# A change to a kernel

A Trainium2 kernel in raw Bass. Each change is traced through the code before it is run; then its result is given, and at the end why.

## The inputs

From the reference program:

~~~python
D_MODEL = 1024
BATCH = 1
SEQ = 512
DEPTH = 4
DEC_BATCH = 8
DEC_SEQ = 1
PAST_LEN = 256
PAGE_SIZE = 128
N_MIXERS = 3
POOL_WINDOWS = (2, 4, 8, 16)
N_POOL_GROUPS = len(POOL_WINDOWS)
POOL_GROUP = D_MODEL // N_POOL_GROUPS
POOL_HIST = max(POOL_WINDOWS) - 1
CONV_WIDTH = 31
CONV_HIST = CONV_WIDTH - 1
N_HEADS = 8
HEAD_DIM = D_MODEL // N_HEADS
QK_DIM = HEAD_DIM // 2
D_FF = -(-8 * D_MODEL // (3 * 256)) * 256
QBLOCK = 128
NORM_EPS = 1e-6
MASK_VALUE = -1e30
N_POOL_LAYERS = len(range(0, DEPTH, N_MIXERS))
N_CONV_LAYERS = len(range(1, DEPTH, N_MIXERS))
N_ATTN_LAYERS = len(range(2, DEPTH, N_MIXERS))
kernel_name = "pool_conv_diffattn_hybrid_step"
~~~

The reference program's inputs, by name, type and shape:

~~~text
x_prompt: float32 [1, 512, 1024]
x_sample: float32 [8, 1, 1024]
state_pool: float32 [2, 8, 15, 1024]
state_conv: float32 [1, 8, 30, 1024]
cache_k: float32 [1, 20, 128, 8, 2, 64]
cache_v: float32 [1, 20, 128, 8, 128]
page_table: int32 [8, 2]
norm_mix: float32 [4, 1024]
norm_ffn: float32 [4, 1024]
pool_w: float32 [2, 4, 256, 256]
pool_scale: float32 [2, 1024]
conv_w_in: float32 [1, 1024, 2048]
conv_b_in: float32 [1, 2048]
conv_dw: float32 [1, 31, 1024]
conv_dw_b: float32 [1, 1024]
conv_ln_g: float32 [1, 1024]
conv_ln_b: float32 [1, 1024]
conv_w_out: float32 [1, 1024, 1024]
conv_b_out: float32 [1, 1024]
attn_w_qkv: float32 [1, 1024, 3072]
attn_q_norm: float32 [1, 64]
attn_k_norm: float32 [1, 64]
attn_lq1: float32 [1, 64]
attn_lk1: float32 [1, 64]
attn_lq2: float32 [1, 64]
attn_lk2: float32 [1, 64]
attn_subln: float32 [1, 128]
attn_w_o: float32 [1, 1024, 1024]
ffn_w_gate: float32 [4, 1024, 2816]
ffn_w_up: float32 [4, 1024, 2816]
ffn_w_down: float32 [4, 2816, 1024]
~~~

## The kernel

This version passes the check below. Parts that the changes do not touch are left out, as marked.

~~~python
import math
from contextlib import ExitStack
import numpy as np
import concourse.bass as bass
from concourse import mybir
F32 = mybir.dt.float32
F32R = mybir.dt.float32r
I32 = mybir.dt.int32
ALU = mybir.AluOpType
ACT = mybir.ActivationFunctionType
AX = mybir.AxisListType
P = 128
# ... lines 13 to 15 left out
T = SEQ + DEC
# ... lines 17 to 31 left out
ITEMS, LOADS, DOWN, DOWN_M = [], [], [], []
# ... lines 33 to 51 left out
PAIRS = _j
# ... lines 53 to 94 left out
    for layer in range(4):
# ... lines 96 to 146 left out
def trunk_step(nc, x_prompt, x_sample, state_pool, state_conv, cache_k, cache_v, page_table,
# ... lines 148 to 154 left out
    with ctx:
        place = [16512]
        def fixed(name, shape, dt=F32):
            t = nc.alloc_sbuf_tensor_at(name, shape, dt, offset=place[0])
            place[0] += (4 * int(np.prod(shape[1:])) + 31) // 32 * 32
            return t
        def overlay(start):
            at = [start]
            def take(name, shape, dt=F32):
                t = nc.alloc_sbuf_tensor_at(name, shape, dt, offset=at[0])
# ... lines 165 to 180 left out
        const = fixed("const", [P, N_CONST])
        vec = fixed("vec", [P, 379])
        avg = fixed("avg", [P, P])
        eps = fixed("eps", [P, 1])
        neg_lam = fixed("neg_lam", [P, 1])
        sub_gain = fixed("sub_gain", [P, 1])
        ks, vs = (fixed(n, [P, P]) for n in ("ks", "vs"))
        half_sign = fixed("half_sign", [P, 1])
        tok = fixed("tok", [P, 16])
        lam_tmp = fixed("lam_tmp", [P, QK + 4])
        stage_at = place[0]
        stage = fixed("stage", [P, D])
        temps_at = place[0]
        take = overlay(temps_at)
        g_buf = take("g_buf", [P, 2, T])
        sg_buf = take("sg_buf", [P, 2, T])
        u_buf = take("u_buf", [P, T])
        h_buf = take("h_buf", [P, 2, T])
        arena_at = take.end
        take = overlay(arena_at)
        h_hi = take("h_hi", [P, FH, T], F32R)
        h_lo_at = take.end
        h_lo = take("h_lo", [P, FH, T], F32R)
        xn0 = take("xn0", [P, KT, HALF])
        xn0_hi = take("xn0_hi", [P, KT, HALF], F32R)
        xt_at = take.end
        xt = take("xt", [P, 3, 4, HALF])
        xt_hi = take("xt_hi", [P, 3, 4, HALF], F32R)
        block0 = take("block0", [P, 2, 512], F32R)
        xn0_lo = nc.alloc_sbuf_tensor_at("xn0_lo", [P, KT, HALF], F32R, offset=xt_at - 2 * 4 * KT * HALF)
# ... lines 211 to 216 stand in the diff
        assert take.end <= h_lo_at + 4 * FH * T
        take = overlay(xin_at)
        late_hi = take("late_hi", [P, 2, 4, HALF], F32R)
        late_lo = take("late_lo", [P, 2, 4, HALF], F32R)
        block1 = take("block1", [P, 2, 512], F32R)
        block2 = take("block2", [P, 2, 512], F32R)
        plain_hi = take("plain_hi", [P, 4, HALF], F32R)
        plain_lo = take("plain_lo", [P, 4, HALF], F32R)
        assert take.end <= rstd_at
        take = overlay(stage_at)
        w_sum = take("w_sum", [P, 4, 512])
        first = take("first", [P, HALF])
        begun = take("begun", [P, 3, HALF])
        with_t2, silu2 = begun[:, 0, :], begun[:, 1:3, :].rearrange("p h c -> p (h c)")
        with_t3, with_t1 = (take(n, [P, HALF]) for n in ("with_t3", "with_t1"))
        gate_n = nc.alloc_sbuf_tensor_at("gate_n", [P, T], F32, offset=stage_at + 4 * 4 * 512)
        up2, h2 = (take(n, [P, T]) for n in ("up2", "h2"))
        assert take.end <= arena_at
        assert arena_end <= nc.sbuf_usable_end
        assert 4 * 4 * D <= arena_at - stage_at
        ident = const[:, C_ID:C_ID + P]
        blk = const[:, C_BLK:C_BLK + P]
        take = overlay(arena_at)
        mix_hi = take("mix_hi", [P, KT, T], F32R)
        mix_lo = take("mix_lo", [P, KT, T], F32R)
        mixer_at = take.end
        take = overlay(mixer_at)
        band_s = take("band_s", [P, 4, 4, BAND])
        gain_rows = take("gain_rows", [P, D])
        smp_diag = take("smp_diag", [DEC, DEC])
# ... lines 247 to 256 left out
        ss_junk = nc.alloc_sbuf_tensor_at("ss_junk", [P, 5, D], F32, offset=arena_at)
        low_at = xin_at + KT * T * 4
        x_turned = nc.alloc_sbuf_tensor_at("x_turned", [P, 4, D], F32, offset=stage_at)
        band_l, hist_l, xs_l, rows_l = (
            nc.alloc_sbuf_tensor_at(name, shape, F32, offset=low_at + 2 * i * T * 4)
# ... lines 262 to 271 left out
        x_out = nc.alloc_sbuf_tensor_at("x_out", [P, 4, T], F32, offset=temps_at)
        prod_s = nc.alloc_sbuf_tensor_at("prod_s", [P, KT // 2, DEC, TAPS], F32, offset=temps_at + 5 * 4 * T)
        assert KT // 2 * DEC * TAPS <= 2 * T
        taps_t = nc.alloc_sbuf_tensor_at("taps_t", [P, SHIFTS, ROUNDS, KT // 2], F32, offset=temps_at + 4 * 4 * T)
        taps_z = nc.alloc_sbuf_tensor_at("taps_z", [P, 4, ROUNDS, KT // 2], F32, offset=temps_at + 4 * 4 * T + 512)
        take = overlay(arena_at)
# ... lines 278 to 289 left out
        assert take.end <= arena_at
# ... lines 291 to 328 left out
        q_cols = nc.alloc_sbuf_tensor_at("q_cols", [P, 2, 4, HEADS, 2 * HEADS], F32, offset=stage_at)
        assert take.end <= rstd_at
        take = overlay(arena_at)
# ... lines 332 to 338 left out
        y_sb = nc.alloc_sbuf_tensor_at("y_sb", [P, KT, SEQ + P], F32, offset=xin_at)
# ... lines 340 to 344 left out
        def sem(name):
            return ctx.enter_context(nc.semaphore(name))
# ... lines 347 to 377 left out
        nsq_ready, nrm_ready, nrm_ln, nrm_exp = sem("nsq_ready"), sem("nrm_ready"), sem("nrm_ln"), sem("nrm_exp")
        qkn_ready, t_ready, t_taken = sem("qkn_ready"), sem("t_ready"), sem("t_taken")
        qk_ready, s_taken, max_ready, exp_done, a_ready, at_ready, at_taken, pv_done = (
            sem(n) for n in ("qk_ready", "s_taken", "max_ready", "exp_done", "a_ready", "at_ready", "at_taken", "pv_done"))
        bias_ready, o_taken, osq_done, oss_done, saved_s = (
            sem(n) for n in ("bias_ready", "o_taken", "osq_done", "oss_done", "saved_s"))
        rows_stored = [sem(f"rows_stored{s}") for s in range(2)]
        kpage_in = [sem(f"kpage_in{s}") for s in range(DEC)]
        vpage_in = [sem(f"vpage_in{s}") for s in range(DEC)]
        keys_turned, keys_act, keys_dve, keys_scored, dec_zeroed, factors_ok, weighted = (
            sem(n) for n in ("keys_turned", "keys_act", "keys_dve", "keys_scored", "dec_zeroed", "factors_ok", "weighted"))
        s_rows_full, dec_max_ok, dec_exp_ok, select_ok, a_dec_full, a_cols_ok = (
            sem(n) for n in ("s_rows_full", "dec_max_ok", "dec_exp_ok", "select_ok", "a_dec_full", "a_cols_ok"))
        rows_s_full, rows_s_taken, os_in_ok, os_sq_ok, os_scaled, os_back = (
            sem(n) for n in ("rows_s_full", "rows_s_taken", "os_in_ok", "os_sq_ok", "os_scaled", "os_back"))
        roots_in, roots_ok, o_scaled, o_back, lam_sums, lam_exps = (
            sem(n) for n in ("roots_in", "roots_ok", "o_scaled", "o_back", "lam_sums", "lam_exps"))
        block = ctx.enter_context(nc.Block())
        blk_hi, blk_lo, blk_done = sem("blk_hi"), sem("blk_lo"), sem("blk_done")
        w_summed, x_scaled, x_summed = sem("w_summed"), sem("x_scaled"), sem("x_summed")
        xs_hi_ok, xs_lo_ok = sem("xs_hi_ok"), sem("xs_lo_ok")
        first_ok, joined = sem("first_ok"), sem("joined")
        XS = ((xn0, xn0_hi, xn0_lo, slice(0, 4)), (xn0, xn0_hi, xn0_lo, slice(4, 8)), (xt, xt_hi, xt_lo, 1),
              (xt, xt_hi, xt_lo, 2), (xt, xt_hi, xt_lo, 0))
        XS = [(own[:, k], hi[:, k], lo[:, k]) for own, hi, lo, k in XS]
        XS += [(xt3[:], late_hi[:, 0], late_lo[:, 0]), (xn1[:, 4:8], late_hi[:, 1], late_lo[:, 1]), (xn1[:, 0:4], plain_hi[:], plain_lo[:])]
        X_SUMMED = (0, 0, 2, 4, 1, 3, 0, 0)
        X_READ = (1, 3, 3, 4, 2, 3, 0, 0)
        X_PLAIN = ((0, 1), (7, 6))
# ... lines 407 to 413 stand in the diff
            if b == 5:
                return raw[:, (q + 1).slot(4), 512:1024]
            return w_sum[:, W_SUM[b], :]
        def smp_bank(q):
            return acc[:, 1, :] if q else bank7[:]
        def halves(t):
            return t.rearrange("p (h c) -> p h c", h=2)
        TP = {"start": 0, "conv": 12, "pool1": 18, "end": 34}
        @block.sync
        def _(sp):
            def into_raw(slot, src, cols):
                sp.dma_start(raw[:, slot, 0:cols].rearrange("p (k c) -> p k c", c=src.shape[-1]), src).then_inc(landed[slot], 16)
            def load(n, src, cols=1024):
                if n.start >= 4:
                    sp.wait_ge(split_lo, n.start - 3)
                into_raw(raw_of(n).slot(4), src, cols)
            def tiles(w, k0, k1, col):
                return w[k0 * P:k1 * P, col].rearrange("(k p) c -> p k c", p=P)
            def load_pool(q):
                for u in range(2):
                    load(At(UNIT[f"pool{q}"] + u), pool_w[q, 2 * u:2 * u + 2].rearrange("g (k p) c -> p (g k) c", p=P))
            def load_ffn(layer):
                base = UNIT[f"ffn{layer}"]
                base_load = raw_of(At(base)).start
                def gate_up(g, f):
                    return tiles((ffn_w_gate, ffn_w_up)[g][layer], 0, KT, slice(f * P, (f + 1) * P))
                def down_tile(half, d):
                    k0, k1 = ((0, 6), (6, FH))[d % 2]
                    return tiles(ffn_w_down[layer], FH * half + k0, FH * half + k1, slice(d // 2 * P, (d // 2 + 1) * P))
# ... lines 443 to 445 left out
                for l, (kind, n, g) in enumerate(LOADS):
# ... lines 447 to 450 left out
                    else:
                        sp.wait_ge(blk_lo, 7 * (PAIRS * layer + n4 + 1))
# ... lines 453 to 535 left out
            sp.wait_ge(blk_done, 7 * 3 * PAIRS)
# ... lines 537 to 549 left out
        @block.tensor
        def _(pe):
# ... lines 552 to 562 left out
            def unit(n, m, hi, lo, k0=0, k1=KT, kn_=KT, before=None):
# ... lines 564 to 566 left out
                for k in range(k0, k1):
                    if before is not None:
                        before(k)
                    last = tile_products(m, k - k0, n.slot(2), hi[:, k, :], lo[:, k, :], k == 0, k == kn_ - 1)
# ... lines 571 to 684 left out
                group(2)
                if q == 0:
                    start_vecs(10, 1, 9)
                    start_vecs(11, 2, 10)
                group(3)
            def keep_warm(to, src):
                pe.matmul(to, ident, src, start=True, stop=True)
            def start_vecs(n, t, taken):
                pe.wait_ge(vecs_in[t > 0], 16 * VEC_LOADS[t > 0])
                pe.wait_ge(tp_taken, taken)
                rows_n = (P, P, 123)[t]
                pe.transpose(bank[n == 11][:, 0:rows_n], vec_rows[0:rows_n, t, :], ident[0:rows_n, 0:rows_n]).then_inc(tp_full, 1)
            def start_tile(n, k, to, taken):
                if taken:
                    pe.wait_ge(tp_taken, taken)
                for b in range(4):
                    pe.wait_ge(rows_in[b], 16)
                    last = pe.transpose(to[:, b * P:(b + 1) * P], x_rows[:, b, k * P:(k + 1) * P], ident)
                last.then_inc(tp_full, 1)
            def tails(b, src, col, n, part):
                if b >= 2:
                    pe.wait_ge(tp_taken, b - 1)
                for k in range(4):
                    last = pe.transpose(bank[b % 2][0:n, k * P:(k + 1) * P], src[:, 4 * part + k, col:col + n], ident)
                last.then_inc(tp_full, 1)
            def ffn(layer):
                u, m0, r = UNIT[f"ffn{layer}"], TILE[f"ffn{layer}"], 2 * layer + 1
                first_unit(At(u), At(m0), r, XIN[r])
                for j in range(1, 2 * PLAIN):
                    unit(At(u + j), At(m0 + j), xin_hi, xin_lo)
# ... lines 715 to 721 stand in the diff
                        for t, (w, v) in enumerate(((hi, x_hi), (hi, x_lo), (lo, x_hi))):
                            last = pe.matmul(BLOCK_BANK[b], w[:, cols], v[:, k, :], start=k + t == 0, stop=k == 3 and t == 2)
                    last.then_inc(blk_done, 1)
# ... lines 725 to 742 stand in the diff
                    for g in range(2):
                        pe.wait_ge(split_lo, u + n + g + 1)
                        s = (u + n + g) % 2
                        for k in range(KT):
                            for h in range(2):
                                _, x_hi, x_lo = XS[X_PLAIN[h][k // 4]]
                                for t, (w, v) in enumerate(((w_hi[s], x_hi), (w_hi[s], x_lo), (w_lo[s], x_hi))):
                                    last = pe.matmul(acc[:, 2 * g + h, 0:HALF], w[:, k * P:(k + 1) * P], v[:, k % 4, :],
                                                     start=k + t == 0, stop=k == KT - 1 and t == 2)
                        last.then_inc(units_done, 1)
                def down(half, i):
                    for c in range(4):
                        d, m = at(u + DOWN[half] + 2 * c, 8, i), at(m0 + DOWN_M[half] + c, 4, i)
                        for j, (k0, k1) in enumerate(((0, 6), (6, FH))):
                            def before(k):
                                pe.wait_ge(h_lo_ok, FT * layer + FH * half + k + 1)
                            unit(d + j, m, h_hi, h_lo, k0, k1, FH, before if c == 0 else None)
                            if half and layer >= 2 and j == 0 and i + c:
                                turn_tile(layer, m0, 4 * i + c - 1)
                tiles_done, plain_f = m0 + 2 * PLAIN, None
                for half in range(2):
                    for kind, n, m, f in ITEMS[half]:
                        if kind == "S":
                            J = PAIRS * layer + n + 1
                            seven_blocks(J - 1, tiles_done, plain_f)
                        else:
                            plain_pair(n, J)
                            tiles_done, plain_f = m0 + m + 2, f + 1
                    tiles_done, plain_f = m0 + DOWN_M[half] + KT, None
                    pe.wait_ge(joined, 5 * J - 3)
# ... lines 773 to 1106 left out
        @block.scalar
        def _(act):
# ... lines 1109 to 1113 left out
            def split(n, cols=1024):
# ... lines 1115 to 1118 left out
                act.activation(w_hi[n.slot(2)][:, 0:cols], raw[:, q.slot(4), 0:cols], ACT.Copy).then_inc(split_hi, 1)
# ... lines 1120 to 1123 left out
            def updated(r, tile0, m, c, gain):
                act.wait_ge(evacuated, (m + (tile0 + 1)).v)
                squares(r, m, c)
                if gain is not None:
                    g = vec[:, gain + m.start:gain + m.start + 1] if m.i is None else vec[:, bass.ds((m + gain).v, 1)]
                    act.activation(tile_of(xin_hi, m), tile_of(x, m), ACT.Copy, scale=g).then_inc(xin_hi_ok, 1)
# ... lines 1130 to 1133 left out
            def take_batch(b, dst, src):
                act.wait_ge(tp_full, b + 1)
                act.activation(dst, src, ACT.Copy).then_inc(tp_taken, 1)
            def pool(q):
# ... lines 1138 to 1140 left out
                def high(m):
                    act.wait_ge(band_full, 8 * q + m + 1)
                    act.activation(mix_hi[:, m, 0:SEQ], pair[:, m % 2, :], ACT.Copy, scale=vec[:, gain + m:gain + m + 1])\
                       .then_inc(mix_hi_ok, 1)
# ... lines 1145 to 1148 left out
                def high_next(m):
                    act.wait_ge(evacuated, TILE[f"pool{q}"] + m + 1)
                    g = V_FFN + 24 * q + m
                    act.activation(xin_hi[:, m, :], x[:, m, :], ACT.Copy, scale=vec[:, g:g + 1]).then_inc(xin_hi_ok, 1)
# ... lines 1153 to 1173 left out
                act.activation(band_s[:, 0, :, 16:BAND], main[:, :, 16:BAND], ACT.Copy, scale=tok[:, RSTD:RSTD + 1])
                act.activation(band_s[:, 0, :, 0:16], band[:, B_EDGE:B_EDGE + 64].rearrange("p (g t) -> p g t", g=4), ACT.Copy,
# ... lines 1176 to 1183 left out
                high(0)
                high(1)
# ... lines 1186 to 1189 left out
                act.activation(mix_hi[:, :, SEQ:T], smp_diff[:], ACT.Copy).then_inc(mix_hi_ok, 1)
                high(2)
                high(3)
# ... lines 1193 to 1196 left out
                high(4)
                high(5)
# ... lines 1199 to 1202 left out
                high(6)
                high(7)
# ... lines 1205 to 1209 left out
                next_tile(4)
                next_tile(5)
                high_next(6)
                high_next(7)
                squares(r, At(6), 6)
                split(At(u + 3))
                squares(r, At(7), 7)
            def take_tile(n, k, src):
                take_batch(n, x[:, k, 0:SEQ], src)
            def ffn(layer):
                u, m0, r = UNIT[f"ffn{layer}"], TILE[f"ffn{layer}"], 2 * layer + 1
                token_scale(r)
                if layer == 0:
                    act.wait_ge(lam_sums, 2)
                    act.activation(lam_tmp[:, QK:QK + 2], lam_tmp[:, QK:QK + 2], ACT.Exp).then_inc(lam_exps, 1)
                if layer == 2:
                    act.wait_ge(stored, 16 * STORED["attn"])
                if layer % 3 == 0:
                    act.wait_ge(state_ready, 2 * (layer // 3) + 2)
                def x_high(b):
                    act.wait_ge(x_scaled, layer + 1)
                    if X_SUMMED[b]:
                        act.wait_ge(x_summed, 4 * layer + X_SUMMED[b])
                    own, hi, _ = XS[b]
                    act.activation(hi, own, ACT.Copy).then_inc(xs_hi_ok, 1)
                def high(j, b):
                    q = raw_of_pair(layer, j)
                    if b < 2:
                        act.wait_ge(landed[q.slot(4)], (q.turn(4).v + 1) * 16)
                    elif b == 5:
# ... lines 1240 to 1268 stand in the diff
                    for b in range(7):
                        if b < 6:
                            act.wait_ge(blk_done, 7 * J + b + 1)
                        if b == 0:
                            act.activation(first[:], acc[:, 0, 0:HALF], ACT.Copy).then_inc(first_ok, 1)
                        if b == 4:
                            act.wait_ge(joined, 5 * J + 1)
                            act.activation(silu2[:, 0:HALF], silu2[:, 0:HALF], ACT.Silu)
                        if b == 6:
                            act.wait_ge(joined, 5 * J + 5)
                            act.activation(silu2[:, HALF:T], silu2[:, HALF:T], ACT.Silu).then_inc(sg_ready, 1)
                            act.wait_ge(blk_done, 7 * J + 7)
                        ahead(b)
                    act.wait_ge(h_ready, (PLAIN + PAIRS) * layer + PLAIN + j + 1)
                    h_high(f)
                def plain(n, m, f, j):
                    act.wait_ge(units_done, u + n + 1)
                    act.activation(halves(silu2), acc[:, 0:2, 0:HALF], ACT.Silu).then_inc(sg_ready, 1)
                    for b in range(1, 5):
                        high(j, b)
                    act.wait_ge(units_done, u + n + 2)
                    high(j, 5)
                    act.wait_ge(evacuated, m0 + m + 2)
                    h_high(f)
                    high(j, 6)
                gain = {0: V_MIX + 8, 1: V_MIX + 16, 2: None, 3: None}[layer]
                def down_first():
                    for c in range(KT):
                        n = At(u + DOWN[0] + 2 * c)
                        if c + 1 < KT:
                            split(n + 2, 768)
                            split(n + 3, 640)
                        else:
                            j = ITEMS[1][0][1]
                            for b in range(3):
                                high(j, b)
                            act.wait_ge(units_done, n.start + 1)
                            for b in (3, 4):
                                high(j, b)
                            act.wait_ge(units_done, n.start + 2)
                            for b in (5, 6):
                                high(j, b)
                def down(i):
                    for c in range(4):
                        n, m = at(u + DOWN[1] + 2 * c, 8, i), at(c, 4, i)
                        last = i != 0 and c == 3 if layer >= 2 else False
                        if n.i is not None or n.start + 2 < UNITS:
                            split(n + 2, 1024 if layer < 2 and c == 3 or last else 768)
                        if layer >= 2 and i + c:
                            take_turned(layer, m.start - 1)
                        if layer == 2 and m.start == KT - 1:
                            updated(r + 1, m0 + DOWN_M[1], m, c, gain)
                        if n.i is not None or n.start + 3 < UNITS:
                            split(n + 3, 1024 if layer < 2 and c == 3 or last else 640)
                        if layer < 2 or layer == 2 and m.start < KT - 1:
                            updated(r + 1, m0 + DOWN_M[1], m, c, gain)
                for half in range(2):
                    for at_item, (kind, n, m, f) in enumerate(ITEMS[half]):
                        after = ITEMS[half][at_item + 1:]
                        if kind == "O":
                            plain(n, m, f, after[0][1])
# ... lines 1330 to 1342 stand in the diff
                        with act.Fori(0, 2) as i:
                            down(i)
                    else:
                        if layer == 2:
                            act.wait_ge(h_lo_ok, 3 * FT)
                        for i in range(2):
                            down(i)
                        if layer == 3:
                            take_turned(layer, KT - 1)
            def take_turned(layer, m):
                tb = TP["pool1" if layer == 2 else "end"] + 2 * m
                cols = slice(m * P, (m + 1) * P)
                if layer == 2:
                    take_batch(tb, x_turned[:, :, cols], bank6[:, :].rearrange("p (b c) -> p b c", b=4))
                    take_batch(tb + 1, xs_l[:, cols], bank7[0:DEC, 0:P])
                else:
                    take_batch(tb, y_sb[:, m, 0:SEQ], bank6[:, :])
                    take_batch(tb + 1, y_sb[0:DEC, m, SEQ:SEQ + P], bank7[0:DEC, 0:P])
            def conv_mixer():
                u, m0 = UNIT["conv_in"], TILE["conv_in"]
                token_scale(2)
                def tap(w, i):
                    return vec[:, V_DW + w * KT + i:V_DW + w * KT + i + 1]
                def products(f0, f1):
                    for f in range(f0, min(f1, TAPS * len(POOL_TILES))):
                        t, w = divmod(f, TAPS)
                        i = POOL_TILES[t]
                        if w == 0:
                            act.wait_ge(glu_ready, i + 1)
                            act.activation(conv[:, i, 0:SEQ], glu[:, i, 0:SEQ], ACT.Identity, scale=tap(0, i),
                                           bias=vec[:, V_DWB + i:V_DWB + i + 1]).then_inc(prod_ready, 1)
                        else:
# ... lines 1375 to 1377 left out
                            act.activation(prod_p[:, p % 3, :], glu[:, i, w:w + SEQ], ACT.Copy, scale=tap(w, i)).then_inc(prod_ready, 1)
# ... lines 1379 to 1419 left out
                for k in range(KT):
# ... lines 1421 to 1424 left out
                    act.activation(mix_hi[:, k, :], conv[:, k, :], ACT.Copy).then_inc(mix_hi_ok, 1)
# ... lines 1426 to 1428 left out
            def attention():
# ... lines 1430 to 1449 left out
                def take_weights(g, piece):
# ... lines 1451 to 1454 left out
                    act.activation(aT[:, 0:w], bank6[:, 0:w], ACT.Copy).then_inc(at_taken, 1)
                def take_keys(i):
                    for n in range(3 * i, min(3 * i + 2, KEY_BANKS)):
                        act.wait_ge(keys_turned, n + 1)
                        b, p = divmod(n, 4)
                        act.activation(k_place[b][:, :, 2 * p * P:2 * (p + 1) * P], acc[:, n % 3, :].rearrange("p (j c) -> p j c", j=2),
                                       ACT.Copy).then_inc(keys_act, 1)
                def take_head(h):
# ... lines 1463 to 1465 left out
                    act.activation(mix_hi[:, h, 0:SEQ], acc[:, TURN_BANK[h], :], ACT.Copy, scale=sub_gain[:]).then_inc(mix_hi_ok, 1)
                for h in range(HEADS + 2):
# ... lines 1468 to 1471 left out
                    if 1 <= h <= HEADS:
# ... lines 1473 to 1475 left out
                        for j, to in enumerate((k_tok, v_tok)):
                            act.activation(to[:, g % 2], pair[:, j, :].rearrange("p (b c) -> p b c", b=4), ACT.Copy).then_inc(t_taken, 1)
# ... lines 1478 to 1521 left out
                act.activation(ks_rows_sb[:], bank7[:, 0:P], ACT.Copy).then_inc(rows_s_taken, 1)
                act.activation(vs_rows_sb[:], bank7[:, P:2 * P], ACT.Copy).then_inc(rows_s_taken, 1)
# ... lines 1524 to 1535 left out
                for t in range(2):
                    here = slice(8 * t, 8 * t + 8)
                    act.activation(flat_cols[:, here, HEADS * t::2 * HEADS + 1][:, :, 0:HEADS], turned[:, here, HEADS * t:HEADS * t + HEADS],
                                   ACT.Copy).then_inc(a_cols_ok, 1)
                act.activation(a_new[:], bank7[:, 0:1], ACT.Copy).then_inc(a_cols_ok, 1)
# ... lines 1541 to 1550 left out
                act.activation(mix_hi[:, :, SEQ:T].rearrange("p h (u g) -> p h u g", u=2),
                               bank7[:, 0:R].rearrange("p (g u h) -> p h u g", g=4, u=4)[:, :, 0:2, :], ACT.Copy,
# ... lines 1553 to 1565 left out
        @block.vector
        def _(dve):
# ... lines 1568 to 1586 left out
            def pool(q):
# ... lines 1588 to 1590 left out
                def low(m):
                    dve.wait_ge(mix_hi_ok, mix + m + 1 + (m > 1))
                    dve.scalar_tensor_tensor(mix_lo[:, m, 0:SEQ], pair[:, m % 2, :], vec[:, gain + m:gain + m + 1],
                                             mix_hi[:, m, 0:SEQ].bitcast(F32), ALU.mult, ALU.subtract).then_inc(mix_lo_ok, 1)
# ... lines 1595 to 1637 left out
                low(0)
                low(1)
# ... lines 1640 to 1652 left out
                low(2)
                low(3)
# ... lines 1655 to 1664 left out
                low(4)
                low(5)
# ... lines 1667 to 1670 left out
                low(6)
                low(7)
# ... lines 1673 to 1680 left out
                split(At(u + 3))
                if q == 0:
                    dve.wait_ge(rows_in[4], 16)
                    state_rows(0)
            def lambdas():
                dve.wait_ge(lam_exps, 1)
                step(dve.tensor_tensor(neg_lam[:], lam_tmp[:, QK + 1:QK + 2], lam_tmp[:, QK:QK + 1], ALU.subtract))
                step(dve.tensor_scalar(neg_lam[:], neg_lam[:], -LAMBDA_INIT, None, ALU.add))
                step(dve.tensor_scalar(sub_gain[:], vec[:, V_SUB:V_SUB + 1], 1.0 - LAMBDA_INIT, None, ALU.mult))
                dve.wait_ge(consts_in, 16)
                step(dve.scalar_tensor_tensor(half_sign[:], const[:, C_HALF + 1:C_HALF + 2], neg_lam[:], const[:, C_HALF:C_HALF + 1],
                                              ALU.mult, ALU.add))
            def ffn(layer):
                u, m0, r = UNIT[f"ffn{layer}"], TILE[f"ffn{layer}"], 2 * layer + 1
                dve.wait_ge(rstd_ready, r + 1)
                if layer == 2:
                    dve.wait_ge(stored, 16 * STORED["attn"])
                if layer % 3 == 0:
                    dve.wait_ge(state_ready, 2 * (layer // 3) + 2)
                def scaled(k):
                    g = vec[:, V_FFN + 8 * layer + k:V_FFN + 8 * layer + k + 1]
                    for h, to in enumerate((xn0, xn1)):
                        cols = slice(h * HALF, (h + 1) * HALF)
                        last = dve.scalar_tensor_tensor(to[:, k, :], x[:, k, cols], g, rstd[:, cols], ALU.mult, ALU.mult)
                    return last
                def x_low(b):
                    dve.wait_ge(xs_hi_ok, 8 * layer + b + 1)
                    if X_READ[b]:
                        dve.wait_ge(x_summed, 4 * layer + X_READ[b])
                    own, hi, lo = XS[b]
# ... lines 1711 to 1717 stand in the diff
                    dve.tensor_tensor(h_lo[:, f % FH, :], h2[:], h_hi[:, f % FH, :].bitcast(F32), ALU.subtract).then_inc(h_lo_ok, 1)
                for c in range(PLAIN):
                    n, f = At(u + 2 * c), FT * layer + c
                    dve.wait_ge(units_done, n.start + 1)
                    if c:
                        dve.wait_ge(sg_ready, f)
                    dve.tensor_tensor(halves(gate_n[:]), accumulator(At(0)), halves(rstd[:]), ALU.mult).then_inc(evacuated, 1)
# ... lines 1725 to 1743 stand in the diff
                    if c + 1 < PLAIN:
                        split(n + 3)
                    h_low(c)
                    if c == 0:
# ... lines 1748 to 1754 stand in the diff
                    for b in range(7):
                        dve.wait_ge(blk_done, 7 * J + b + 1)
                        if b == 2:
                            dve.wait_ge(first_ok, J + 1)
                            dve.tensor_tensor(begun[:, 0:2, :], acc[:, 1:3, 0:HALF], first[:].unsqueeze(1).to_broadcast([P, 2, HALF]), ALU.add)\
                               .then_inc(joined, 1)
                        if b == 3:
                            dve.wait_ge(joined, 5 * J + 1)
                            dve.tensor_tensor(with_t3[:], acc[:, 3, 0:HALF], with_t2, ALU.add).then_inc(joined, 1)
                        if b == 4:
                            dve.tensor_tensor(with_t1[:], BLOCK_BANK[4], with_t2, ALU.add).then_inc(joined, 1)
                        if b == 5:
                            dve.wait_ge(joined, 5 * J + 2)
                            dve.tensor_tensor(halves(up2[:]), pair[:, :, 0:HALF], with_t3[:].unsqueeze(1).to_broadcast([P, 2, HALF]), ALU.add)\
                               .then_inc(joined, 1)
                        if b == 6:
                            dve.wait_ge(joined, 5 * J + 3)
                            dve.tensor_tensor(silu2[:, HALF:T], BLOCK_BANK[6], with_t1[:], ALU.add).then_inc(joined, 1)
                            dve.wait_ge(sg_ready, FT * layer + f + 1)
                            dve.wait_ge(joined, 5 * J + 5)
                            dve.tensor_tensor(h2[:], up2[:], silu2, ALU.mult).then_inc(h_ready, 1)
                        ahead(b)
                    h_low(f)
                def plain(n, m, f, j):
                    dve.wait_ge(units_done, u + n + 1)
                    for b in range(1, 5):
                        low(j, b)
                    dve.wait_ge(units_done, u + n + 2)
                    dve.wait_ge(sg_ready, FT * layer + f + 1)
                    dve.wait_ge(h_lo_ok, FT * layer + f)
                    dve.tensor_tensor(halves(h2[:]), acc[:, 2:4, 0:HALF], halves(silu2), ALU.mult).then_inc(evacuated, 2)
                    low(j, 5)
                    h_low(f)
                    low(j, 6)
                gain = {0: V_MIX + 8, 1: V_MIX + 16, 2: None, 3: None}[layer]
                def down_first():
                    for c in range(KT):
# ... lines 1792 to 1795 left out
                        else:
                            for b in range(5):
                                low(j, b)
                        dve.wait_ge(units_done, n.start + 2)
                        dve.tensor_tensor(halves(x[:, c, :]), accumulator(At(c)), halves(x[:, c, :]), ALU.add).then_inc(evacuated, 1)
                        if c + 1 < KT:
                            split(n + 3, 640)
                        else:
                            for b in (5, 6):
                                low(j, b)
                def down(i):
                    for c in range(4):
                        n, m = at(u + DOWN[1] + 2 * c, 8, i), at(c, 4, i)
                        last = i != 0 and c == 3 if layer >= 2 else False
                        if n.i is not None or n.start + 2 < UNITS:
                            split(n + 2, 1024 if layer < 2 and c == 3 or last else 768)
                        dve.wait_ge(units_done, (n + 2).v)
                        out = tile_of(x, m) if layer < 3 else x_out[:, c, :]
                        dve.tensor_tensor(halves(out), accumulator(At(c)), halves(tile_of(x, m)), ALU.add)\
                           .then_inc(evacuated, 1)
                        if n.i is not None or n.start + 3 < UNITS:
                            if layer == 2 and n.i is None and m.start == KT - 1:
                                dve.wait_ge(sq_ready, 48)
                                dve.wait_ge(sq_added, 47)
                                dve.tensor_tensor(sqacc[:], sqacc[:], sq[:, 1, :], ALU.add).then_inc(sq_added, 1)
                            split(n + 3, 1024 if layer < 2 and c == 3 or last else 640)
                        if gain is not None:
                            next_low(XIN[r + 1], m, gain)
                for half in range(2):
                    for at_item, (kind, n, m, f) in enumerate(ITEMS[half]):
                        after = ITEMS[half][at_item + 1:]
                        if kind == "O":
                            plain(n, m, f, after[0][1])
# ... lines 1829 to 1841 stand in the diff
                        down_first()
                    elif layer < 2:
                        with dve.Fori(0, 2) as i:
                            down(i)
                    else:
                        for i in range(2):
                            down(i)
            def conv_mixer():
                u, m0 = UNIT["conv_in"], TILE["conv_in"]
                dve.wait_ge(rstd_ready, 3)
                step(dve.memset(glu[:, :, 0:HIST_C], 0.0))
                n = SHIFTS * KT * (ROUNDS - 1)
                by_shift = taps_t[:].rearrange("p s r i -> p r s i")
                step(dve.tensor_copy(by_shift[:, 0:ROUNDS - 1], vec[:, V_DW:V_DW + n].rearrange(
                    "p (r s i) -> p r s i", r=ROUNDS - 1, s=SHIFTS)[:, :, :, PE_TILES[0]:KT]))
                step(dve.memset(by_shift[:, ROUNDS - 1], 0.0))
                dve.tensor_copy(by_shift[:, ROUNDS - 1, 0:SHIFTS - 1], vec[:, V_DW + n:V_DW + TAPS * KT].rearrange(
                    "p (s i) -> p s i", s=SHIFTS - 1)[:, :, PE_TILES[0]:KT]).then_inc(taps_ready, 1)
                def taps(f0, f1):
                    for f in range(f0, f1):
                        t, w = divmod(f, TAPS)
                        i = DVE_TILES[t]
                        tap = vec[:, V_DW + w * KT + i:V_DW + w * KT + i + 1]
                        tap_sum = pair[:, t % 2, :]
                        out = conv[:, i, 0:SEQ] if w == TAPS - 1 else tap_sum
                        if w == 0:
                            ins = dve.tensor_scalar(out, glu[:, i, 0:SEQ], tap, vec[:, V_DWB + i:V_DWB + i + 1], ALU.mult, ALU.add)
                        else:
                            ins = dve.scalar_tensor_tensor(out, glu[:, i, w:w + SEQ], tap, tap_sum, ALU.mult, ALU.add)
# ... lines 1871 to 2116 left out
        @block.gpsimd
        def _(pool_e):
# ... lines 2119 to 2171 left out
            def ffn(layer):
# ... lines 2173 to 2179 left out
                for j in range(PAIRS):
                    q, J = raw_of_pair(layer, j), PAIRS * layer + j
# ... lines 2182 to 2184 left out
                    if J:
                        pool_e.wait_ge(blk_lo, 7 * J - 2)
                    pool_e.tensor_tensor(w_sum[:, 0, :], up[:, 0:512], up[:, 512:1024], ALU.add).then_inc(w_summed, 1)
                    pool_e.wait_ge(w_summed, 4 * J + 1)
                    pool_e.tensor_tensor(w_sum[:, 1, :], w_sum[:, 0, :], gate[:, 0:512], ALU.subtract).then_inc(w_summed, 1)
                    pool_e.tensor_tensor(w_sum[:, 2, :], gate[:, 0:512], up[:, 0:512], ALU.subtract).then_inc(w_summed, 1)
                    if J:
                        pool_e.wait_ge(blk_lo, 7 * J)
                    pool_e.wait_ge(w_summed, 4 * J + 2)
# ... lines 2194 to 2312 left out
~~~

## The check

Each version is built for the chip and then run in the instruction-level simulator with its race detector on. The run must end, and the outputs must be finite and agree with the reference within bounds. A version can fail by a data race, a semaphore race, a deadlock, NaN or inf, wrong values, a read of memory that it has not written, or a refusal by the build. The simulator fills memory that was never written with NaN and refuses most reads of bytes that still belong to an earlier tile. The race detector takes semaphore waits and drains, with what follows from them, as order. Queue order serves between TensorE's matmuls and transposes, except in the row-tile case below; on another engine it does not order a compute instruction's write after an earlier compute instruction's read, whatever the distance. It also counts as data races, when nothing orders them, two engines on one PSUM bank and 32-partition quadrant, reads included; two matmuls from different row tiles of one tiling mode into one bank and quadrant; and two Pool instructions in which different Q7 cores both read or both write the same 16 partitions, the cores being counted from each operand's start partition. A wait on an engine's compute instruction covers its earlier compute instructions. Most reads of SBUF or PSUM bytes last written under another tensor's name are refused, padding included.

## Change 1, to the kernel above

~~~diff
--- before.py
+++ after.py
@@ -211,6 +211,7 @@
         xt_lo = nc.alloc_sbuf_tensor_at("xt_lo", [P, 3, 4, HALF], F32R, offset=xt_at)
         arena_end = arena_at + 2 * 4 * FT * T
         assert take.end <= arena_end
+        early = [nc.alloc_sbuf_tensor_at(f"early{n}", [P, 2, 512], F32R, offset=arena_at + (5 + 2 * n) * 4 * T) for n in range(2)]
         take = overlay(h_lo_at + 5 * 4 * T)
         xn1 = take("xn1", [P, KT, HALF])
         xt3 = take("xt3", [P, 4, HALF])
@@ -407,7 +408,10 @@
         BLOCK_BANK = tuple(acc[:, b, 0:HALF] for b in (0, 2, 1, 3)) + (pair[:, 1, 0:HALF], pair[:, 0, 0:HALF], bank6[:, 0:HALF])
         BLOCK_W = [(t[:, 0, :], t[:, 1, :]) for t in (block0, block1, block2)]
         BLOCK_W += [(w_hi[b // 2][:, b % 2 * 512:b % 2 * 512 + 512], w_lo[b // 2][:, b % 2 * 512:b % 2 * 512 + 512]) for b in range(4)]
+        EARLY_W = [(t[:, 0, :], t[:, 1, :]) for t in early]
         W_SUM = (None, None, 1, 2, 0, None, 3)
+        def block_w(j, b):
+            return EARLY_W[b - 1] if j == 0 and b in (1, 2) else BLOCK_W[b]
         def block_of(b, q):
             if b < 2:
                 return raw[:, q.slot(4), 512 * b:512 * b + 512]
@@ -715,7 +719,7 @@
                 def block(J, b):
                     pe.wait_ge(blk_lo, 7 * J + b + 1)
                     pe.wait_ge(xs_lo_ok, 8 * layer + b + 1)
-                    hi, lo = BLOCK_W[b]
+                    hi, lo = block_w(J - PAIRS * layer, b)
                     _, x_hi, x_lo = XS[b]
                     for k in range(4):
                         cols = slice(k * P, (k + 1) * P)
@@ -725,18 +729,16 @@
                 def seven_blocks(J, tiles_done, f):
                     if J:
                         pe.wait_ge(first_ok, J)
-                        pe.wait_ge(joined, 5 * J - 1)
                     if f is None:
                         pe.wait_ge(evacuated, tiles_done - 1)
                     else:
                         pe.wait_ge(sg_ready, FT * layer + f)
                     block(J, 0)
                     pe.wait_ge(evacuated, tiles_done)
-                    for b in range(1, 6):
+                    for b, joins in ((1, 1), (2, 1), (3, 2), (4, 4), (5, 4), (6, 5)):
+                        if J:
+                            pe.wait_ge(joined, 5 * J - 5 + joins)
                         block(J, b)
-                    if J:
-                        pe.wait_ge(joined, 5 * J)
-                    block(J, 6)
                 def plain_pair(n, J):
                     pe.wait_ge(joined, 5 * J - 3)
                     pe.wait_ge(xs_lo_ok, 8 * layer + 8)
@@ -1240,29 +1242,34 @@
                         act.wait_ge(landed[(q + 1).slot(4)], ((q + 1).turn(4).v + 1) * 16)
                     else:
                         act.wait_ge(w_summed, 4 * (PAIRS * layer + j) + W_SUM[b] + 1)
-                    act.activation(BLOCK_W[b][0], block_of(b, q), ACT.Copy).then_inc(blk_hi, 1)
+                    act.activation(block_w(j, b)[0], block_of(b, q), ACT.Copy).then_inc(blk_hi, 1)
                 def h_high(f):
                     act.activation(h_hi[:, f % FH, :], h2[:], ACT.Copy).then_inc(h_hi_ok, 1)
                 for c in range(PLAIN):
                     n, f = At(u + 2 * c), (PLAIN + PAIRS) * layer + c
                     if c + 1 < PLAIN:
                         split(n + 2)
+                    else:
+                        for b in range(3):
+                            high(0, b)
                     act.wait_ge(evacuated, m0 + 2 * c + 1)
                     act.activation(silu2, gate_n[:], ACT.Silu).then_inc(sg_ready, 1)
                     if c + 1 < PLAIN:
                         split(n + 3)
                     else:
-                        high(0, 0)
+                        for b in (3, 4):
+                            high(0, b)
                         x_high(4)
                         act.wait_ge(units_done, u + 2 * PLAIN)
-                        for b in range(1, 5):
-                            high(0, b)
                         for b in (5, 6):
                             x_high(b)
                             high(0, b)
+                        for b in (0, 1):
+                            act.wait_ge(blk_done, 7 * PAIRS * layer + b + 1)
+                            high(1, b)
                     act.wait_ge(h_ready, f + 1)
                     h_high(c)
-                    for b in ((), (0,), (1, 2, 3), (7,))[c]:
+                    for b in ((), (0,), (1, 2, 3), ())[c]:
                         x_high(b)
                 def join(j, f, ahead):
                     J = PAIRS * layer + j
@@ -1330,13 +1337,16 @@
                             continue
                         def ahead(b):
                             if after and after[0][0] == "S":
-                                high(after[0][1], b)
+                                if n or b > 1:
+                                    high(after[0][1], b)
                             elif b in (4, 6):
                                 units = after[0][1] if after else DOWN[half]
                                 split(At(u + units + b // 2 - 2), 1024 if after else (768, 640)[b // 2 - 2])
                             elif b == 5 and after:
                                 high(after[1][1], 0)
                         join(n, f, ahead)
+                        if n == 0:
+                            x_high(7)
                     if half == 0:
                         down_first()
                     elif layer < 2:
@@ -1711,7 +1721,7 @@
                     dve.tensor_tensor(lo, own, hi.bitcast(F32), ALU.subtract).then_inc(xs_lo_ok, 1)
                 def low(j, b):
                     dve.wait_ge(blk_hi, 7 * (PAIRS * layer + j) + b + 1)
-                    hi, lo = BLOCK_W[b]
+                    hi, lo = block_w(j, b)
                     dve.tensor_tensor(lo, block_of(b, raw_of_pair(layer, j)), hi.bitcast(F32), ALU.subtract).then_inc(blk_lo, 1)
                 def h_low(f):
                     dve.wait_ge(h_hi_ok, FT * layer + f + 1)
@@ -1725,19 +1735,21 @@
                     if c + 1 < PLAIN:
                         split(n + 2)
                     else:
-                        low(0, 0)
-                        x_low(4)
+                        for b in range(4):
+                            low(0, b)
                     if c == 0:
                         for k in range(4):
                             scaled(k)
                     dve.wait_ge(units_done, n.start + 2)
                     dve.tensor_tensor(halves(up2[:]), accumulator(At(1)), halves(rstd[:]), ALU.mult).then_inc(evacuated, 1)
                     if c + 1 == PLAIN:
-                        for b in range(1, 5):
-                            low(0, b)
+                        x_low(4)
+                        low(0, 4)
                         for b in (5, 6):
                             x_low(b)
                             low(0, b)
+                        for b in (0, 1):
+                            low(1, b)
                     dve.wait_ge(sg_ready, f + 1)
                     dve.wait_ge(evacuated, m0 + 2 * c + 2)
                     dve.tensor_tensor(h2[:], up2[:], silu2, ALU.mult).then_inc(h_ready, 1)
@@ -1748,7 +1760,7 @@
                         for k in range(4, KT):
                             last = scaled(k)
                         last.then_inc(x_scaled, 1)
-                    for b in ((), (0,), (1, 2, 3), (7,))[c]:
+                    for b in ((), (0,), (1, 2, 3), ())[c]:
                         x_low(b)
                 def join(j, f, ahead):
                     J = PAIRS * layer + j
@@ -1829,13 +1841,16 @@
                             continue
                         def ahead(b):
                             if after and after[0][0] == "S":
-                                low(after[0][1], b)
+                                if n or b > 1:
+                                    low(after[0][1], b)
                             elif b in (4, 6):
                                 units = after[0][1] if after else DOWN[half]
                                 split(At(u + units + b // 2 - 2), 1024 if after else (768, 640)[b // 2 - 2])
                             elif b == 5 and after:
                                 low(after[1][1], 0)
                         join(n, f, ahead)
+                        if n == 0:
+                            x_low(7)
                     if half == 0:
                         if layer == 0:
                             lambdas()
~~~

### Trace

1. Hunks in order.
 - Memory: `early0`/`early1`, F32R [P,2,512], inside `h_hi`.
 - Operands: `block_w(j, b)` picks them for pair 0, blocks 1 and 2; the PE's `block` uses it.
 - PE `seven_blocks`: the wait `joined >= 5*J - 1` goes, and a wait per block comes in.
 - ACT: for the fourth plain tile (c=3), `high(0,0..4)` move earlier, `high(1,0)` and `high(1,1)` are added behind `blk_done`, and `x_high(7)` moves behind join 0. Join 0 skips blocks 0 and 1 in `ahead`.
 - DVE: similar moves with `low` and `x_low`, but `low(0,0)` keeps its place, `low(0,4)` stays behind `up2` and `x_low(4)` goes behind it.

2. Addresses. T = 520, so a row of `h_hi` is 2080 bytes. D_FF = 2816 gives FT = 22 and FH = 11. `early0` starts at row 5 (10400 bytes, a multiple of 32) and takes 4096 of the 4160 bytes of rows 5 and 6. `early1` takes rows 7 and 8. Both fit in 11 rows and do not meet each other. Tiles c=0..3 write rows 0..3 and join 0 (f=4) writes row 4, so these writes miss `early`.

3. Who held rows 5 to 8 before? `mix_hi` covers rows 0-7 and `mix_lo` rows 8-15. Their PE reads precede the ffn units in program order, and matmuls complete in program order, as the Trainium skill's TensorE page states. ACT reaches c=3 after `h_ready` of c=2, which follows `units_done` u+6. Any older storage in these rows already had to be free for the mixer's writes.

4. Who writes over `early` afterwards? The earliest is `h_high(5)`, after join 0. In join 0, `act.wait_ge(blk_done, 7 * J + 7)` covers PE reads of both tiles, and through `blk_lo` also DVE's reads and writes. `h_high` then rewrites whole rows under the name `h_hi`, so later reads by `down` see their own name. The operands are legal: ACT and DVE write F32R, as for `block0`.

5. Weight buffers at c=3. Blocks 3 and 4 use `w_hi[0]`; 5 and 6 use `w_hi[1]`. Does `high(0,3)`, now before `units_done >= u+8`, overwrite a tile in use? Unit u+6 must own slot 0, so u must be even. UNIT is not printed, but `plain` frees 3 and 4 at `units_done u+n+1` and 5 at `u+n+2`, which puts first units of pairs in slot 0. With that, `act.wait_ge(evacuated, m0 + 2 * c + 1)` = m0+7 follows DVE's wait for unit u+6. DVE's `low(0,3)` stands behind the same unit wait. Blocks 5 and 6 remain behind `units_done, u + 2 * PLAIN`.

6. The `xin` overlay. `block1`, `block2`, `late_*` and `plain_*` share bytes with `xin_hi`/`xin_lo`, which the plain units read. Pair 0 no longer touches block1 or block2, either before the wait for unit u+8 or after it. `high(1,1)` and `high(1,2)` stand after that wait, and DVE follows through `blk_hi`. That is clean.

7. Progress at c=3, base 0. ACT: high 0,1,2; evacuated m0+7; silu; high 3,4; x_high 4; units_done u+8; x_high 5, high 5, x_high 6, high 6; blk_done 1; high(1,0); blk_done 2; high(1,1). DVE: low 0..3; units_done u+8; up2; x_low 4, low 4, x_low 5, low 5, x_low 6, low 6; low(1,0), low(1,1). PE block 0 needs blk_lo 1, xs_lo 1 and m0+7; block 1 needs 2, 2 and m0+8. All of these come before ACT's wait for blk_done 2. No cycle. Counts: pair 0 gives blk_hi/blk_lo 1..7, pair 1 starts at 8 and 9, and join 0 adds 10..14. `block0` is overwritten only after blk_done 1.

8. Does this require the second item to be S? If it were O, join 0's `elif b == 5` would issue `high(1,0)` twice. The ITEMS lines are left out; the first item is S because `plain_pair(n, J)` needs J. No printed line shows a fault. Raw slots: pair 1's slots, if loaded directly after pair 0, need only split_lo of units u+6 and u+7, issued at c=2.

9. PSUM under the new waits. Block-to-bank: 0 acc0, 1 acc2, 2 acc1, 3 acc3, 4 pair1, 5 pair0, 6 bank6. Last readers in join J-1: acc0 by ACT (`first_ok` J); acc1 and acc2 at joined 5J-4; acc3 at 5J-3; both pair banks at 5J-1; bank6 at 5J. The tuple gives 5J-4, 5J-4, 5J-3, 5J-1, 5J-1, 5J. Every bank closes exactly. At a layer's first pair these counts are old and already met, while `evacuated` protects acc.

10. What else did the removed `joined >= 5*J - 1` protect? `first` is rewritten by ACT at b=0 while DVE reads it in the previous join: ACT already passed `act.wait_ge(joined, 5 * J + 5)` there. `begun`, `up2` and `with_t3` are rewritten by DVE after its own reads: `h_low` waits `h_hi_ok`, which follows `h_ready`, covering those reads. `h2` after `h_low`'s read: DVE's own wait on joined 5J+5 covers it.

11. `x_high(7)`/`x_low(7)` after join 0. `xn1[0:4]` occupies rows 5 and 6 of `h_lo`; join 0 writes only row 4. The next threat is `h_low(5)` on DVE after DVE's own read. In an S item, DVE waits joined 5J+1, whose instruction comes after `x_low(7)`; in an O item, `units_done` follows PE's `xs_lo_ok >= 8*layer + 8`. The gpsimd reads of `xn1` were covered at `X_READ[3]` = 4. The order of xs counts stays 0..7, and the first `plain_pair` comes after S0.

12. `x_low(4)` moved behind `up2`: it needs xs_hi_ok 5, which ACT gives without any later DVE step. `high(0,2)` needs w_summed 2, whose printed guard is blk_lo 7J-2 from the previous pair. No loop arises.

13. Weighing. The riskiest access is block 0 of the next pair starting on `first_ok` alone, closed by the exact bank table of step 9 and by ACT's joined 5J+5 wait. The other is `early` in `h_hi`, closed by blk_done 7J+7. What remains open is the unprinted ITEMS order and unit parity. The forecast is a pass.

Verdict before the run: it passes the check (chance of passing: 81 in 100).

### Result

The version passed the check. It also gave the right result on a Trainium2 chip.

## Why change 1 passed

A near version failed with a data race:

~~~text
RaceCondition: Single-core race (core 0)
WRITE(block0_83) without proper synchronization with prior op READ(block0_83) which is DVE instruction #89, but this WRITE is only synchronized with DVE instructions through #88.
Prior Instruction I-22247 : DVE TensorTensor wait:S[blk_hi]>=1 out=[dt.float32r@block0_83_set+512:[[1024, 128], [1, 512]]] in=[dt.float32@raw_56_set+2048:[[4096, 128], [1, 512]], dt.float32@block0_83_set:[[1024, 128], [1, 512]]] op=AluOpType.subtract  update:S[blk_lo]++1
[cut]
~~~

From that version to this one:

~~~diff
--- before.py
+++ after.py
@@ -1266,4 +1266,5 @@
                             high(0, b)
                         for b in (0, 1):
+                            act.wait_ge(blk_done, 7 * PAIRS * layer + b + 1)
                             high(1, b)
                     act.wait_ge(h_ready, f + 1)
~~~

The tightest reuse is `block0`. Pair 0 keeps block 0 there, and ACT's early `high(1, b)` with b = 0 writes the same tile while pair 0 is still being consumed. Its users are DVE's `low(0, 0)`, which reads the high half and writes the low half, and PE's `block(J, 0)`, which reads both.

`act.wait_ge(blk_done, 7 * PAIRS * layer + b + 1)` closes this. PE increments `blk_done` on block 0's last matmul, after `pe.wait_ge(blk_lo, 7 * J + b + 1)`, so the wait covers both users.

The near version lacks only that line. Its message names the reader: the subtract waiting `blk_hi`>=1, with `block0` as input and `block0`+512 as output. That is layer 0's `low(0, 0)`, DVE #89. The write's own instruction is cut; it is likely ACT's `high(1, 0)`. Synchronization only through #88 fits the newest DVE increment that ACT's printed waits reach there, `evacuated` m0+7 (the `x_scaled` waits in `x_high` name an older one), since the `gate_n` product stands directly before `low(0, 0)`. ACT's later `units_done` wait orders PE's plain units, not this DVE read.

The rule comes from the message: a write needs order with an earlier read on another engine. Blocks 1 and 2 avoid the conflict differently, since pair 0 uses `early` for them.

The trace in hindsight. The forecast was right. Step 7 decided it: "`block0` is overwritten only after blk_done 1" is exactly the line the near version lacks, although step 13 ranked the PSUM waits and `early` as riskier. Step 9's recount holds: the waits are 5J-4, 5J-4, 5J-3, 5J-1, 5J-1 and 5J, each reaching the bank's last read.

Step 5 inferred the parity of `u`, and step 8 the first item of ITEMS and, conditionally, the raw slots; the lines that set them are left out. The pass shows no failure from either, without printing those values.

To carry over. When the next pair's weight conversion is hoisted ahead of the current pair's blocks, list every reader of the reused tile, the DVE subtract as well as the matmul, and find the wait on the writing engine that covers both.
